# Fox-attention trunk kernel: residual kept token-major in one tile, x loading folded into the first query projection, output projection and its evacuation rewritten

A Trainium2 kernel in Tile, reviewed for correctness before it was run.

## The reference

~~~python
import jax, jax.numpy as jnp
from jax import lax
import numpy as np
D_MODEL = 2048
BATCH = 1
SEQ = 256
DEPTH = 1
N_MIXERS = 4
HEAD_DIM = 128
N_HEADS = D_MODEL // HEAD_DIM
Q_BLOCK = 128
EPS = 1e-6
FOX_FGATE_BIAS = 2.0
MLA_Q_RANK = 512
MLA_KV_RANK = 512
MLA_NOPE = 128
MLA_ROPE = 64
MLA_V = 128
ROPE_THETA = 10000.0
SGU_CHUNK = 128
SGU_WIDTH = D_MODEL
SGU_GROUP_DIM = 128
SGU_GROUPS = SGU_WIDTH // SGU_GROUP_DIM
D_FF = 5632
CONV_WIDTH = 3
kernel_name = 'hybrid_interleaved_fox_mla_stickbreak_sgu'
def _n_layers_of(m):
    return len(range(m, DEPTH, N_MIXERS))
def rms_norm(x, gain):
    x32 = x.astype(jnp.float32)
    y = x32 * lax.rsqrt(jnp.mean(x32 * x32, axis=-1, keepdims=True) + EPS)
    return (y * gain.astype(jnp.float32)).astype(x.dtype)
def _sweep_query_blocks(block_fn, seq):
    out = lax.map(block_fn, jnp.arange(seq // Q_BLOCK))
    nb, b, qb, h, dv = out.shape
    return out.transpose(1, 0, 2, 3, 4).reshape(b, seq, h * dv)
def _causal_softmax(s, start, v):
    seq = s.shape[-1]
    q_pos = start + jnp.arange(Q_BLOCK)
    allowed = jnp.arange(seq)[None, :] <= q_pos[:, None]
    p = jax.nn.softmax(jnp.where(allowed, s, -jnp.inf), axis=-1)
    return jnp.einsum('bhqs,bshd->bqhd', p.astype(v.dtype), v)
def fox_mixer(h, w_in, b_f, q_gain, k_gain, w_out):
    bsz, seq, _ = h.shape
    hd = N_HEADS * HEAD_DIM
    q, k, v, f_logit = jnp.split(h @ w_in, [hd, 2 * hd, 3 * hd], axis=-1)
    q = rms_norm(q.reshape(bsz, seq, N_HEADS, HEAD_DIM), q_gain)
    k = rms_norm(k.reshape(bsz, seq, N_HEADS, HEAD_DIM), k_gain)
    v = v.reshape(bsz, seq, N_HEADS, HEAD_DIM)
    log_f = jax.nn.log_sigmoid(f_logit.astype(jnp.float32) + b_f.astype(jnp.float32))
    cum = jnp.cumsum(log_f, axis=1).transpose(0, 2, 1)
    scale = HEAD_DIM ** -0.5
    def block(i):
        start = i * Q_BLOCK
        qb = lax.dynamic_slice_in_dim(q, start, Q_BLOCK, axis=1)
        cq = lax.dynamic_slice_in_dim(cum, start, Q_BLOCK, axis=2)
        s = jnp.einsum('bqhd,bshd->bhqs', qb, k, preferred_element_type=jnp.float32) * scale
        s = s + (cq[..., :, None] - cum[:, :, None, :])
        return _causal_softmax(s, start, v)
    return _sweep_query_blocks(block, seq) @ w_out
def _rope_tables(positions):
    inv_freq = ROPE_THETA ** (-jnp.arange(0, MLA_ROPE, 2, dtype=jnp.float32) / MLA_ROPE)
    ang = positions.astype(jnp.float32)[..., None] * inv_freq
    return jnp.cos(ang)[:, :, None, :], jnp.sin(ang)[:, :, None, :]
def _apply_rope(x, cos, sin):
    x1, x2 = jnp.split(x.astype(jnp.float32), 2, axis=-1)
    return jnp.concatenate([x1 * cos - x2 * sin, x1 * sin + x2 * cos], axis=-1).astype(x.dtype)
def mla_mixer(h, positions, w_in, q_a_gain, kv_a_gain, w_q_b, w_kv_b, q_gain, k_gain, w_out):
    bsz, seq, _ = h.shape
    c_q, c_kv, k_rope = jnp.split(h @ w_in, [MLA_Q_RANK, MLA_Q_RANK + MLA_KV_RANK], axis=-1)
    q = (rms_norm(c_q, q_a_gain) @ w_q_b).reshape(bsz, seq, N_HEADS, MLA_NOPE + MLA_ROPE)
    kv = (rms_norm(c_kv, kv_a_gain) @ w_kv_b).reshape(bsz, seq, N_HEADS, MLA_NOPE + MLA_V)
    q_nope, q_rope = jnp.split(q, [MLA_NOPE], axis=-1)
    k_nope, v = jnp.split(kv, [MLA_NOPE], axis=-1)
    cos, sin = _rope_tables(positions)
    q_nope = rms_norm(q_nope, q_gain[:MLA_NOPE])
    k_nope = rms_norm(k_nope, k_gain[:MLA_NOPE])
    q_rope = _apply_rope(rms_norm(q_rope, q_gain[MLA_NOPE:]), cos, sin)
    k_rope = _apply_rope(rms_norm(k_rope[:, :, None, :], k_gain[MLA_NOPE:]), cos, sin)
    q = jnp.concatenate([q_nope, q_rope], axis=-1)
    k = jnp.concatenate([k_nope, jnp.broadcast_to(k_rope, (bsz, seq, N_HEADS, MLA_ROPE))], axis=-1)
    scale = (MLA_NOPE + MLA_ROPE) ** -0.5
    def block(i):
        start = i * Q_BLOCK
        qb = lax.dynamic_slice_in_dim(q, start, Q_BLOCK, axis=1)
        s = jnp.einsum('bqhd,bshd->bhqs', qb, k, preferred_element_type=jnp.float32) * scale
        return _causal_softmax(s, start, v)
    return _sweep_query_blocks(block, seq) @ w_out
def stick_breaking_mixer(h, w_in, q_gain, k_gain, w_out):
    bsz, seq, _ = h.shape
    hd = N_HEADS * HEAD_DIM
    q, k, v = jnp.split(h @ w_in, [hd, 2 * hd], axis=-1)
    q = rms_norm(q.reshape(bsz, seq, N_HEADS, HEAD_DIM), q_gain)
    k = rms_norm(k.reshape(bsz, seq, N_HEADS, HEAD_DIM), k_gain)
    v = v.reshape(bsz, seq, N_HEADS, HEAD_DIM)
    scale = HEAD_DIM ** -0.5
    def block(i):
        start = i * Q_BLOCK
        qb = lax.dynamic_slice_in_dim(q, start, Q_BLOCK, axis=1)
        z = jnp.einsum('bqhd,bshd->bhqs', qb, k, preferred_element_type=jnp.float32) * scale
        q_pos = start + jnp.arange(Q_BLOCK)
        strict = jnp.arange(seq)[None, :] < q_pos[:, None]
        log_keep = jnp.where(strict, -jax.nn.softplus(z), 0.0)
        after = lax.cumsum(log_keep, axis=3, reverse=True) - log_keep
        a = jnp.where(strict, jnp.exp(jax.nn.log_sigmoid(z) + after), 0.0)
        return jnp.einsum('bhqs,bshd->bqhd', a.astype(v.dtype), v)
    return _sweep_query_blocks(block, seq) @ w_out
def sgu_mixer(h, w_in, v_gain, w_s, b_s, w_out):
    bsz, seq, _ = h.shape
    u, vv = jnp.split(jax.nn.gelu(h @ w_in), 2, axis=-1)
    vv = rms_norm(vv, v_gain)
    n_chunks = seq // SGU_CHUNK
    vv = vv.reshape(bsz, n_chunks, SGU_CHUNK, SGU_GROUPS, SGU_GROUP_DIM)
    causal = jnp.tril(jnp.ones((SGU_CHUNK, SGU_CHUNK), dtype=bool))
    ws = jnp.where(causal[None], w_s, 0.0).astype(vv.dtype)
    mixed = jnp.einsum('gts,bnsgc->bntgc', ws, vv) + b_s.T[:, :, None]
    return (u * mixed.reshape(bsz, seq, SGU_WIDTH)) @ w_out
def conv_ffn(h, w_up, conv_w, conv_b, w_down):
    seq = h.shape[1]
    up = h @ w_up
    padded = jnp.pad(up, ((0, 0), (CONV_WIDTH - 1, 0), (0, 0)))
    y = conv_b + conv_w[0] * padded[:, 0:seq]
    for tap in range(1, CONV_WIDTH):
        y = y + conv_w[tap] * padded[:, tap:tap + seq]
    gate, val = jnp.split(y, 2, axis=-1)
    return (jax.nn.silu(gate) * val) @ w_down
def setup_inputs(seed: int = 0) -> dict:
    key = jax.random.key(seed)
    ks = iter(list(jax.random.split(key, 32)))
    def w(shape, fan_in):
        return jax.random.normal(next(ks), shape, jnp.float32) * fan_in ** -0.5
    def gain(shape):
        return 1.0 + 0.1 * jax.random.normal(next(ks), shape, jnp.float32)
    n_a, n_b, n_c, n_d = (_n_layers_of(m) for m in range(N_MIXERS))
    hd = N_HEADS * HEAD_DIM
    x = jax.random.normal(next(ks), (BATCH, SEQ, D_MODEL), jnp.float32)
    offset = jax.random.randint(next(ks), (BATCH, 1), 0, 4096, dtype=jnp.int32)
    positions = offset + jnp.arange(SEQ, dtype=jnp.int32)[None, :]
    return {
        'x': x,
        'positions': positions,
        'mix_norm': gain((DEPTH, D_MODEL)),
        'ffn_norm': gain((DEPTH, D_MODEL)),
        'fox_w_in': w((n_a, D_MODEL, 3 * hd + N_HEADS), D_MODEL),
        'fox_b_f': FOX_FGATE_BIAS + 0.5 * jax.random.normal(next(ks), (n_a, N_HEADS), jnp.float32),
        'fox_q_gain': gain((n_a, HEAD_DIM)),
        'fox_k_gain': gain((n_a, HEAD_DIM)),
        'fox_w_out': w((n_a, hd, D_MODEL), hd),
        'mla_w_in': w((n_b, D_MODEL, MLA_Q_RANK + MLA_KV_RANK + MLA_ROPE), D_MODEL),
        'mla_q_a_gain': gain((n_b, MLA_Q_RANK)),
        'mla_kv_a_gain': gain((n_b, MLA_KV_RANK)),
        'mla_w_q_b': w((n_b, MLA_Q_RANK, N_HEADS * (MLA_NOPE + MLA_ROPE)), MLA_Q_RANK),
        'mla_w_kv_b': w((n_b, MLA_KV_RANK, N_HEADS * (MLA_NOPE + MLA_V)), MLA_KV_RANK),
        'mla_q_gain': gain((n_b, MLA_NOPE + MLA_ROPE)),
        'mla_k_gain': gain((n_b, MLA_NOPE + MLA_ROPE)),
        'mla_w_out': w((n_b, N_HEADS * MLA_V, D_MODEL), N_HEADS * MLA_V),
        'sb_w_in': w((n_c, D_MODEL, 3 * hd), D_MODEL),
        'sb_q_gain': gain((n_c, HEAD_DIM)),
        'sb_k_gain': gain((n_c, HEAD_DIM)),
        'sb_w_out': w((n_c, hd, D_MODEL), hd),
        'sgu_w_in': w((n_d, D_MODEL, 2 * SGU_WIDTH), D_MODEL),
        'sgu_v_gain': gain((n_d, SGU_WIDTH)),
        'sgu_w_s': w((n_d, SGU_GROUPS, SGU_CHUNK, SGU_CHUNK), SGU_CHUNK),
        'sgu_b_s': gain((n_d, SGU_GROUPS, SGU_CHUNK)),
        'sgu_w_out': w((n_d, SGU_WIDTH, D_MODEL), SGU_WIDTH),
        'ffn_w_up': w((DEPTH, D_MODEL, 2 * D_FF), D_MODEL),
        'ffn_conv_w': w((DEPTH, CONV_WIDTH, 2 * D_FF), CONV_WIDTH),
        'ffn_conv_b': 0.01 * jax.random.normal(next(ks), (DEPTH, 2 * D_FF), jnp.float32),
        'ffn_w_down': w((DEPTH, D_FF, D_MODEL), D_FF),
    }
def reference(x, positions, mix_norm, ffn_norm,
              fox_w_in, fox_b_f, fox_q_gain, fox_k_gain, fox_w_out,
              mla_w_in, mla_q_a_gain, mla_kv_a_gain, mla_w_q_b, mla_w_kv_b,
              mla_q_gain, mla_k_gain, mla_w_out,
              sb_w_in, sb_q_gain, sb_k_gain, sb_w_out,
              sgu_w_in, sgu_v_gain, sgu_w_s, sgu_b_s, sgu_w_out,
              ffn_w_up, ffn_conv_w, ffn_conv_b, ffn_w_down):
    h = x
    for i in range(DEPTH):
        m, j = i % N_MIXERS, i // N_MIXERS
        a = rms_norm(h, mix_norm[i])
        if m == 0:
            mixed = fox_mixer(a, fox_w_in[j], fox_b_f[j], fox_q_gain[j], fox_k_gain[j], fox_w_out[j])
        elif m == 1:
            mixed = mla_mixer(a, positions, mla_w_in[j], mla_q_a_gain[j], mla_kv_a_gain[j],
                              mla_w_q_b[j], mla_w_kv_b[j], mla_q_gain[j], mla_k_gain[j], mla_w_out[j])
        elif m == 2:
            mixed = stick_breaking_mixer(a, sb_w_in[j], sb_q_gain[j], sb_k_gain[j], sb_w_out[j])
        else:
            mixed = sgu_mixer(a, sgu_w_in[j], sgu_v_gain[j], sgu_w_s[j], sgu_b_s[j], sgu_w_out[j])
        h = h + mixed
        h = h + conv_ffn(rms_norm(h, ffn_norm[i]), ffn_w_up[i], ffn_conv_w[i], ffn_conv_b[i], ffn_w_down[i])
    return h
_drawn_inputs = setup_inputs
def setup_inputs(seed=0):
    import zlib
    import numpy as np
    out = dict(_drawn_inputs(seed))
    spreads = {}
    factors = {'ffn_conv_b': 8.0}
    for name, (base, spread) in spreads.items():
        noise = np.random.default_rng([zlib.crc32(name.encode()), seed]).standard_normal(out[name].shape)
        drawn = base * np.exp(spread * noise) if base else spread * noise
        out[name] = __import__('jax').numpy.asarray(drawn.astype(out[name].dtype))
    for name, factor in factors.items():
        out[name] = (out[name] * factor).astype(out[name].dtype)
    return out
~~~

## The kernel before

This version passed the check below.

~~~python
from collections import deque
from contextlib import ExitStack
import concourse.bass as bass
import concourse.tile as tile
from concourse import mybir
from concourse.masks import make_identity
from concourse._compat import with_exitstack
F32 = mybir.dt.float32
F32R = mybir.dt.float32r
AF = mybir.ActivationFunctionType
ALU = mybir.AluOpType
AX = mybir.AxisListType
P = 128
S = 256
NT = S // P
D = 2048
KT = D // P
HD = 128
NH = 16
FF = 5632
FT = FF // P
EPS = 1e-6
FILL = -3.0e38
WEL = 2048
HEL = 1024
HBUF = 5
LAG_P = 3
LAG_V = 5
@with_exitstack
def trunk_kernel(
    ctx: ExitStack,
    tc: tile.TileContext,
    x: bass.AP,
    mix_norm: bass.AP,
    ffn_norm: bass.AP,
    w_in: bass.AP,
    b_f: bass.AP,
    q_gain: bass.AP,
    k_gain: bass.AP,
    w_out: bass.AP,
    w_up: bass.AP,
    conv_w: bass.AP,
    conv_b: bass.AP,
    w_down: bass.AP,
    out: bass.AP,
):
    nc = tc.nc
    PSUM = bass.MemoryType.PSUM
    const = ctx.enter_context(tc.tile_pool(name="const", bufs=1))
    wraw = ctx.enter_context(tc.tile_pool(name="wraw", bufs=4))
    whi = ctx.enter_context(tc.tile_pool(name="whi", bufs=HBUF))
    wlo = ctx.enter_context(tc.tile_pool(name="wlo", bufs=HBUF))
    ps = ctx.enter_context(tc.tile_pool(name="ps", bufs=4, space=PSUM))
    dram = ctx.enter_context(tc.tile_pool(name="dram", bufs=1, space=bass.MemoryType.DRAM))
    def bank(name, tag="sm"):
        return ps.tile([P, 512], F32, tag=tag, name=name)
    bg = deque()
    def nop():
        pass
    def tick():
        if bg:
            bg.popleft()()
    ones = const.tile([P, 1], F32, name="ones")
    nc.gpsimd.memset(ones, 1.0)
    ident = const.tile([P, P], F32, name="ident")
    make_identity(nc, ident)
    rows_m = const.tile([16, P], F32, name="rows_m")
    nc.sync.dma_start(rows_m, mix_norm[0].rearrange("(k p) -> k p", p=P))
    gmix = const.tile([P, KT], F32, name="gmix")
    pg = bank("pg")
    nc.tensor.transpose(pg[:, 0:KT], rows_m, ident[0:KT, 0:KT])
    nc.vector.tensor_copy(gmix, pg[:, 0:KT])
    gains = const.tile([P, 18], F32, name="gains")
    def other_gains():
        pg = bank("pg2")
        nc.tensor.transpose(pg[:, 0:18], rows, ident[0:18, 0:18])
        nc.vector.tensor_copy(gains, pg[:, 0:18])
        nc.vector.tensor_scalar(
            gains[:, 16:17], gains[:, 16:17], HD ** -0.5, None, op0=ALU.mult
        )
    bg.append(other_gains)
    neghalf = const.tile([P, 16], F32, name="neghalf")
    nc.gpsimd.memset(neghalf, -0.5)
    upper = const.tile([P, P], F32, name="upper")
    nc.gpsimd.memset(upper, 1.0)
    nc.gpsimd.affine_select(
        out=upper, in_=upper, compare_op=ALU.is_ge, fill=0.0,
        base=0, pattern=[[1, P]], channel_multiplier=-1,
    )
    rows = const.tile([18, P], F32, name="rows")
    nc.gpsimd.dma_start(rows[0:16, :], ffn_norm[0].rearrange("(k p) -> k p", p=P))
    nc.gpsimd.dma_start(rows[16:17, :], q_gain)
    nc.gpsimd.dma_start(rows[17:18, :], k_gain)
    bfb = const.tile([P, NH], F32, name="bfb")
    nc.gpsimd.dma_start(bfb, b_f.to_broadcast([P, NH]))
    def split_load(srcs, kk, n, name, dma=None):
        raw = wraw.tile([P, WEL], F32, tag="raw", name=f"raw_{name}")
        rv = raw[:, 0 : kk * n].rearrange("p (k n) -> p k n", n=n)
        for lo_c, hi_c, src in srcs:
            (dma or nc.sync).dma_start(rv[:, :, lo_c:hi_c], src)
        hv, lv = [], []
        step = max(1, HEL // n)
        for j in range(0, kk, step):
            w = min(step, kk - j)
            hi = whi.tile([P, HEL], F32R, tag="hi", name=f"hi_{name}_{j}")
            lo = wlo.tile([P, HEL], F32R, tag="lo", name=f"lo_{name}_{j}")
            src = raw[:, j * n : (j + w) * n]
            nc.scalar.copy(hi[:, 0 : w * n], src)
            nc.vector.tensor_tensor(
                lo[:, 0 : w * n], src, hi[:, 0 : w * n].bitcast(F32), op=ALU.subtract
            )
            hv += [hi[:, i * n : (i + 1) * n] for i in range(w)]
            lv += [lo[:, i * n : (i + 1) * n] for i in range(w)]
        return hv, lv
    acts = ctx.enter_context(tc.tile_pool(name="acts", bufs=1))
    xT = acts.tile([P, KT, S], F32, tag="resT", name="xT")
    xs = [acts.tile([P, 2, S], F32R, tag=f"as{k}", name=f"xs{k}") for k in range(KT)]
    rx = const.tile([P, NT], F32, name="rx")
    def rsqrt_mean(dst, ssq, n_mean, cols):
        nc.vector.tensor_scalar(
            dst, ssq, 1.0 / n_mean, EPS, op0=ALU.mult, op1=ALU.add
        )
        nc.gpsimd.tensor_tensor(dst, dst, neghalf[:, 0:cols], op=ALU.pow)
    xv = x.rearrange("o (t p) d -> p (o t) d", p=P)
    xn = []
    for c in range(4):
        xc = acts.tile([P, NT, 512], F32, tag=f"os{c}", name=f"xn{c}")
        w = 256 if c == 0 else 512
        for b in range(0, 512, w):
            nc.scalar.dma_start(xc[:, :, b : b + w], xv[:, :, c * 512 + b : c * 512 + b + w])
        xn.append(xc)
    warm = const.tile([P, 1], F32, name="warm")
    nc.scalar.copy(warm, ones)
    xcopies = []
    for kp in range(KT // 2):
        pt = bank(f"xt{kp}", "mm" if kp in (2, 4) else "sm")
        for j in range(2):
            for t in range(NT):
                k = 2 * kp + j
                nc.tensor.transpose(
                    pt[:, j * S + t * P : j * S + (t + 1) * P],
                    xn[k // 4][:, t, (k % 4) * P : (k % 4 + 1) * P], ident,
                )
        for j in range(2):
            k = 2 * kp + j
            src = pt[:, j * S : (j + 1) * S]
            g = gmix[:, k : k + 1]
            nc.scalar.activation(xs[k][:, 0, :], src, AF.Copy, scale=g)
            nc.vector.scalar_tensor_tensor(
                xs[k][:, 1, :], src, g, xs[k][:, 0, :].bitcast(F32),
                op0=ALU.mult, op1=ALU.subtract,
            )
        keep = (nc.scalar.copy, nc.vector.tensor_copy)[kp % 2]
        xcopies.append(lambda kp=kp, pt=pt, keep=keep: keep(
            xT[:, 2 * kp : 2 * kp + 2, :], pt.rearrange("p (k s) -> p k s", s=S)
        ))
        if kp >= 4 and kp < 6:
            xcopies.pop(0)()
    def x_stats():
        for f in xcopies:
            f()
        ssx = const.tile([P, NT, 4], F32, name="ssx")
        sqx = acts.tile([P, 512], F32, tag="os4", name="sqx")
        for t in range(NT):
            for c in range(4):
                nc.scalar.activation(
                    sqx, xn[c][:, t, :], AF.Square, accum_out=ssx[:, t, c : c + 1]
                )
        nc.vector.tensor_reduce(rx, ssx, axis=AX.X, op=ALU.add)
        rsqrt_mean(rx, rx, D, NT)
    os_ = [None] * NH
    cum = const.tile([P, NT, NH], F32, name="cum")
    wi = w_in[0].rearrange("(k p) c -> p k c", p=P)
    hp_ = ctx.enter_context(tc.tile_pool(name="hp", bufs=2))
    hT = xT
    hs = []
    hs_new = lambda: [acts.tile([P, 2, S], F32R, tag=f"as{k}", name=f"hs{k}") for k in range(KT)]
    ssq = const.tile([P, S], F32, name="ssq")
    def mm_run(run):
        for o, hv, lv, a, first, last in run:
            nc.tensor.matmul(o[:, 0:512], lhsT=hv, rhs=a.rearrange("p a s -> p (a s)"), start=first, stop=False)
        for o, hv, lv, a, first, last in run:
            nc.tensor.matmul(o[:, 0:S], lhsT=lv, rhs=a[:, 0, :], start=False, stop=last)
    wo = w_out[0].rearrange("(k p) c -> p k c", p=P)
    def out_part(pts, b, k0, kk):
        for kb in range(0, kk, 4):
            kn = min(4, kk - kb)
            hv, lv = split_load(
                [(0, 512, wo[:, k0 + kb : k0 + kb + kn, b * 512 : (b + 1) * 512])], kn, 512, f"o{b}_{k0 + kb}"
            )
            mm_run([
                (pts[i], hv[j][:, i * P : (i + 1) * P], lv[j][:, i * P : (i + 1) * P],
                 os_[k], k == 8, k == (1 if b == 0 else 7))
                for j, k in enumerate(range(k0 + kb, k0 + kb + kn)) for i in range(4)
            ])
            for _ in range(0, kn, 2):
                tick()
    def out_evac(pts, b):
        for i in range(4):
            k = 4 * b + i
            t = hp_.tile([P, S], F32, tag="ht", name=f"ht{k}")
            nc.scalar.copy(t, pts[i][:, S:512])
            nc.vector.tensor_tensor(t, pts[i][:, 0:S], t, op=ALU.add)
            nc.vector.tensor_tensor(hT[:, k, :], hT[:, k, :], t, op=ALU.add)
            g = gains[:, k : k + 1]
            nc.scalar.activation(hs[k][:, 0, :], hT[:, k, :], AF.Copy, scale=g)
            nc.vector.scalar_tensor_tensor(
                hs[k][:, 1, :], hT[:, k, :], g, hs[k][:, 0, :].bitcast(F32),
                op0=ALU.mult, op1=ALU.subtract,
            )
            sq = hp_.tile([P, S], F32, tag="hsq", name=f"hsq{k}")
            nc.scalar.activation(sq, hT[:, k, :], AF.Square)
            if k == 0:
                nc.vector.tensor_copy(ssq, sq)
            else:
                nc.vector.tensor_tensor(ssq, ssq, sq, op=ALU.add)
    with tc.tile_pool(name="att", bufs=2) as att, tc.tile_pool(name="ckp", bufs=1) as ckp:
        scr = dram.tile([NH, S], F32, name="scr")
        def chunk(cols, n, kbs, name):
            pts = [bank(f"pq{name}_{t}", "mm") for t in range(NT)]
            k0 = 0
            for bi, kk in enumerate(kbs):
                srcs = [
                    (a, a + w, wi[:, k0 : k0 + kk, c : c + w]) for a, c, w in cols
                ]
                hv, lv = split_load(srcs, kk, n, f"{name}_{bi}")
                for j in range(kk):
                    k = k0 + j
                    for t in range(NT):
                        o = pts[t][:, 0:n]
                        ah = xs[k][:, 0, t * P : (t + 1) * P]
                        al = xs[k][:, 1, t * P : (t + 1) * P]
                        nc.tensor.matmul(o, lhsT=ah, rhs=hv[j], start=(k == 0), stop=False)
                        nc.tensor.matmul(o, lhsT=ah, rhs=lv[j], start=False, stop=False)
                        nc.tensor.matmul(o, lhsT=al, rhs=hv[j], start=False, stop=(k == KT - 1))
                    if (k + 1) % (2 if n > 256 else 4) == 0:
                        tick()
                k0 += kk
            return pts
        def kblocks(n):
            kk = 8 if n <= 256 else 4
            r, left = [], KT
            while left:
                r.append(min(kk, left))
                left -= r[-1]
            return r
        def forget(pts, off):
            z = att.tile([P, NT, NH], F32, tag="fz", name="fz", bufs=1)
            for t in range(NT):
                nc.vector.scalar_tensor_tensor(
                    z[:, t, :], pts[t][:, off : off + NH], rx[:, t : t + 1], bfb,
                    op0=ALU.mult, op1=ALU.add,
                )
            e = att.tile([P, NT, NH], F32, tag="fe", name="fe", bufs=1)
            nc.scalar.activation(e, z, AF.Abs)
            nc.scalar.activation(e, e, AF.Exp, scale=-1.0)
            u = att.tile([P, NT, NH], F32, tag="fu", name="fu", bufs=1)
            nc.vector.tensor_scalar(u, e, 1.0, None, op0=ALU.add)
            ln = att.tile([P, NT, NH], F32, tag="fl", name="fl", bufs=1)
            nc.scalar.activation(ln, u, AF.Ln)
            d = att.tile([P, NT, NH], F32, tag="fd", name="fd", bufs=1)
            nc.vector.scalar_tensor_tensor(
                d, u, -1.0, e, op0=ALU.add, op1=ALU.subtract
            )
            nc.vector.reciprocal(u, u)
            nc.vector.tensor_tensor(d, d, u, op=ALU.mult)
            nc.vector.tensor_tensor(ln, ln, d, op=ALU.subtract)
            nc.vector.tensor_scalar(z, z, 0.0, None, op0=ALU.min)
            nc.vector.tensor_tensor(z, z, ln, op=ALU.subtract)
            return z
        def cumulate(z):
            pc = bank("pcum")
            ones_b = ckp.tile([P, P], F32, name="ones_b")
            nc.gpsimd.memset(ones_b, 1.0)
            nc.tensor.matmul(pc[:, 0:NH], lhsT=upper, rhs=z[:, 0, :], start=True, stop=True)
            nc.tensor.matmul(pc[:, NH : 2 * NH], lhsT=ones_b, rhs=z[:, 0, :], start=True, stop=False)
            nc.tensor.matmul(pc[:, NH : 2 * NH], lhsT=upper, rhs=z[:, 1, :], start=False, stop=True)
            nc.vector.tensor_copy(cum.rearrange("p t h -> p (t h)"), pc[:, 0 : 2 * NH])
        def cumulate_T():
            pct = bank("pcumT")
            for t in range(NT):
                nc.tensor.transpose(pct[0:NH, t * P : (t + 1) * P], cum[:, t, :], ident)
            cumT = ckp.tile([NH, S], F32, name="cumT")
            nc.vector.tensor_copy(cumT, pct[0:NH, 0:S])
            nc.gpsimd.dma_start(scr, cumT)
        def qk_evac(pts, nh, name):
            sb = att.tile([P, NT, 4 * HD], F32, tag=f"{name}sb", name=f"{name}sb", bufs=2 if name == "v" else 1)
            for t in range(NT):
                nc.scalar.activation(
                    sb[:, t, 0 : nh * HD], pts[t][:, 0 : nh * HD], AF.Copy,
                    scale=rx[:, t : t + 1],
                )
            return sb
        def qk_norm(sb, i, nh, grp):
            ss = att.tile([P, NT, 4], F32, tag=f"ss{i}", name=f"ss{i}_{grp}")
            for t in range(NT):
                sq = att.tile([P, 4 * HD], F32, tag="sq", name=f"sq{grp}_{i}{t}", bufs=1)
                b = sb[:, t, 0 : nh * HD]
                nc.vector.tensor_tensor(sq[:, 0 : nh * HD], b, b, op=ALU.mult)
                nc.vector.tensor_reduce(
                    ss[:, t, 0:nh],
                    sq[:, 0 : nh * HD].rearrange("p (h d) -> p h d", d=HD),
                    axis=AX.X, op=ALU.add,
                )
            v = ss[:, :, 0:nh]
            nc.vector.tensor_scalar(v, v, 1.0 / HD, EPS, op0=ALU.mult, op1=ALU.add)
            nc.gpsimd.tensor_tensor(
                v, v, neghalf[:, 0 : 2 * nh].rearrange("p (t h) -> p t h", t=NT), op=ALU.pow
            )
            for t in range(NT):
                for h in range(nh):
                    nc.vector.tensor_scalar(
                        sb[:, t, h * HD : (h + 1) * HD], sb[:, t, h * HD : (h + 1) * HD],
                        ss[:, t, h : h + 1], None, op0=ALU.mult,
                    )
        def qk_turn(sb, i, nh, grp):
            tT = att.tile([P, 4, S], F32, tag=f"T{i}", name=f"T{i}_{grp}", bufs=1)
            def pair(hp, w):
                pt = bank(f"pT{i}_{grp}_{hp}")
                for h in range(w):
                    for t in range(NT):
                        nc.tensor.transpose(
                            pt[:, h * S + t * P : h * S + (t + 1) * P],
                            sb[:, t, (hp + h) * HD : (hp + h + 1) * HD], ident,
                        )
                nc.scalar.activation(
                    tT[:, hp : hp + w, :],
                    pt[:, 0 : w * S].rearrange("p (h s) -> p h s", s=S),
                    AF.Copy, scale=gains[:, 16 + i : 17 + i],
                )
            return tT, [
                (lambda hp=hp: pair(hp, min(2, nh - hp))) for hp in range(0, nh, 2)
            ]
        def scores(hh, h, qT, kT, ckB):
            bias = att.tile([P, 3 * P], F32, tag="bias", name=f"bias{hh}")
            nc.gpsimd.tensor_scalar(
                bias[:, 0:P], ckB[:, h, 0:P], -1.0, cum[:, 0, hh : hh + 1],
                op0=ALU.mult, op1=ALU.add,
            )
            nc.gpsimd.tensor_scalar(
                bias[:, P : 3 * P], ckB[:, h, :], -1.0, cum[:, 1, hh : hh + 1],
                op0=ALU.mult, op1=ALU.add,
            )
            for a in (0, 2 * P):
                nc.gpsimd.affine_select(
                    out=bias[:, a : a + P], in_=bias[:, a : a + P], compare_op=ALU.is_ge,
                    fill=FILL, base=0, pattern=[[-1, P]], channel_multiplier=1,
                )
            sc = bank(f"sc{hh}")
            nc.tensor.matmul(sc[:, 0:P], lhsT=qT[:, h, 0:P], rhs=kT[:, h, 0:P], start=True, stop=True)
            nc.tensor.matmul(sc[:, P : 3 * P], lhsT=qT[:, h, P:S], rhs=kT[:, h, :], start=True, stop=True)
            s = att.tile([P, 3 * P], F32, tag="s", name=f"s{hh}", bufs=4)
            st = att.tile([P, 4], F32, tag="st", name=f"st{hh}", bufs=4)
            segs = ((0, P), (P, 3 * P))
            for i, (a, b) in enumerate(segs):
                nc.vector.tensor_tensor_reduce(
                    s[:, a:b], sc[:, a:b], bias[:, a:b], 1.0, FILL,
                    ALU.add, ALU.max, accum_out=st[:, i : i + 1],
                )
            nc.vector.tensor_scalar(st[:, 0:2], st[:, 0:2], -1.0, None, op0=ALU.mult)
            for i, (a, b) in enumerate(segs):
                nc.scalar.activation(
                    s[:, a:b], s[:, a:b], AF.Exp, bias=st[:, i : i + 1],
                    accum_out=st[:, 2 + i : 3 + i],
                )
            nc.vector.reciprocal(st[:, 2:4], st[:, 2:4])
            for i, (a, b) in enumerate(segs):
                nc.vector.tensor_scalar(
                    s[:, a:b], s[:, a:b], st[:, 2 + i : 3 + i], None, op0=ALU.mult
                )
            return s
        def turn_p(hh, s):
            pp = bank(f"pp{hh}")
            for i in range(3):
                nc.tensor.transpose(pp[:, i * P : (i + 1) * P], s[:, i * P : (i + 1) * P], ident)
            pT = att.tile([P, 3 * P], F32, tag="pT", name=f"pT{hh}")
            nc.vector.tensor_copy(pT, pp[:, 0 : 3 * P])
            return pT
        def mix_v(hh, h, pT, vsb):
            po = bank(f"po{hh}")
            nc.tensor.matmul(
                po[:, 0:S], lhsT=vsb[:, 0, h * HD : (h + 1) * HD], rhs=pT[:, 0:S],
                start=True, stop=False,
            )
            nc.tensor.matmul(
                po[:, P:S], lhsT=vsb[:, 1, h * HD : (h + 1) * HD], rhs=pT[:, S : 3 * P],
                start=False, stop=True,
            )
            if os_[hh] is None:
                pair = acts.tile([P, 2, 2, S], F32R, tag=f"os{hh // 2}", name=f"os{hh // 2}")
                os_[hh & ~1], os_[hh | 1] = pair[:, 0], pair[:, 1]
            nc.scalar.copy(os_[hh][:, 0, :], po[:, 0:S])
            nc.vector.tensor_tensor(
                os_[hh][:, 1, :], po[:, 0:S], os_[hh][:, 0, :].bitcast(F32), op=ALU.subtract
            )
        def attend_steps(g, h0, nh, qT, kT, vsb):
            st = {}
            def step(i):
                if i == 0:
                    st["ckB"] = ckB = att.tile([P, 4, S], F32, tag="ckB", name=f"ckB{g}", bufs=1)
                    nc.gpsimd.dma_start(
                        ckB[:, 0:nh, :].rearrange("p h s -> p (h s)"),
                        scr[h0 : h0 + nh, :].rearrange("h s -> (h s)").unsqueeze(0).to_broadcast([P, nh * S]),
                    )
                    return
                i -= 1
                if 0 <= i - LAG_V < nh:
                    h = i - LAG_V
                    mix_v(h0 + h, h, st["p", h], vsb)
                if 0 <= i - LAG_P < nh:
                    h = i - LAG_P
                    st["p", h] = turn_p(h0 + h, st["s", h])
                if i < nh:
                    st["s", i] = scores(h0 + i, i, qT, kT, st["ckB"])
            return [(lambda i=i: step(i)) for i in range(nh + LAG_V + 1)]
        groups = [(13, 3), (9, 4), (5, 4), (2, 3), (0, 2)]
        for g, (h0, nh) in enumerate(groups):
            n = nh * HD
            pq = chunk([(0, h0 * HD, n)], n, [1, 1, 2, 4, 4, 4] if g == 0 else kblocks(n), f"q{g}")
            if g == 0:
                x_stats()
            qsb = qk_evac(pq, nh, "q")
            qk_norm(qsb, 0, nh, g)
            qT, turns = qk_turn(qsb, 0, nh, g)
            bg.extend([nop] * max(0, 3 - len(bg)))
            bg.extend(turns)
            pk = chunk([(0, D + h0 * HD, n)], n, kblocks(n), f"k{g}")
            ksb = qk_evac(pk, nh, "k")
            qk_norm(ksb, 1, nh, g)
            kT, turns = qk_turn(ksb, 1, nh, g)
            bg.extend([nop] * 3)
            bg.extend(turns)
            nf = NH if g == 0 else 0
            pv = chunk([(0, 2 * D + h0 * HD, n + nf)], n + nf, kblocks(n), f"v{g}")
            if g == 0:
                z = forget(pv, n)
                bg.extend([nop] * 2)
                bg.append(lambda: cumulate(z))
                bg.append(cumulate_T)
                bg.extend([nop] * 2)
            vsb = qk_evac(pv, nh, "v")
            bg.extend(attend_steps(g, h0, nh, qT, kT, vsb))
        hs += hs_new()
        pb = [bank(f"po_0_{i}", "mm") for i in range(4)]
        out_part(pb, 0, 8, 8)
        out_part(pb, 0, 2, 6)
        while bg:
            tick()
    out_part(pb, 0, 0, 2)
    out_evac(pb, 0)
    for b in range(1, 4):
        pts = [bank(f"po_{b}_{i}", ("mm", "sm")[b % 2]) for i in range(4)]
        out_part(pts, b, 8, 8)
        out_part(pts, b, 0, 8)
        out_evac(pts, b)
    gp = ctx.enter_context(tc.tile_pool(name="gp", bufs=3))
    fp = ctx.enter_context(tc.tile_pool(name="fp", bufs=1))
    crow = [fp.tile([2 * FT, P], F32, name=f"crow{j}") for j in range(4)]
    for j in range(3):
        nc.gpsimd.dma_start(crow[j], conv_w[0, j].rearrange("(f p) -> f p", p=P))
    nc.gpsimd.dma_start(crow[3], conv_b[0].rearrange("(f p) -> f p", p=P))
    convp = fp.tile([P, 4, 2 * FT], F32, name="convp")
    def conv_turn():
        for j in range(4):
            pc = bank(f"pconv{j}")
            nc.tensor.transpose(pc[:, 0 : 2 * FT], crow[j], ident[0 : 2 * FT, 0 : 2 * FT])
            nc.vector.tensor_copy(convp[:, j, :], pc[:, 0 : 2 * FT])
    rh = const.tile([P, NT], F32, name="rh")
    rhB = const.tile([P, S], F32, name="rhB")
    def rstd_h():
        pr = bank("prh")
        for t in range(NT):
            nc.tensor.matmul(pr[:, t : t + 1], lhsT=ssq[:, t * P : (t + 1) * P], rhs=ones, start=True, stop=True)
        nc.vector.tensor_scalar(rh, pr[:, 0:NT], 1.0 / D, EPS, op0=ALU.mult, op1=ALU.add)
        nc.gpsimd.tensor_tensor(rh, rh, neghalf[:, 0:NT], op=ALU.pow)
    def spread_rstd():
        prb = bank("prb")
        for t in range(NT):
            nc.tensor.matmul(
                prb[:, t * P : (t + 1) * P], lhsT=rh[:, t : t + 1].to_broadcast([P, P]), rhs=ident,
                start=True, stop=True,
            )
        nc.vector.tensor_copy(rhB, prb[:, 0:S])
    def turn_h(t, q):
        pt = bank(f"phn{t}_{q}")
        for j in range(4):
            nc.tensor.transpose(
                pt[:, j * P : (j + 1) * P], hT[:, 4 * q + j, t * P : (t + 1) * P], ident
            )
        nc.any.tensor_copy(hn[q][:, t, :], pt)
    bg.extend([nop, conv_turn, rstd_h, nop, nop, spread_rstd])
    bg.extend([(lambda t=t, q=q: turn_h(t, q)) for t in range(NT) for q in range(4)])
    hn = [acts.tile([P, NT, 512], F32, tag=f"os{c}", name=f"hn{c}") for c in range(4)]
    NPAD = 6
    pads = [fp.tile([P, S + 2], F32, name=f"pad{j}") for j in range(NPAD)]
    for j in range(NPAD):
        nc.gpsimd.memset(pads[j][:, 0:2], 0.0)
    npad = [0]
    wu = w_up[0].rearrange("(k p) c -> p k c", p=P)
    wd = w_down[0].rearrange("(k p) c -> p k c", p=P)
    def conv(pt, f, name):
        t = fp.tile([P, S], F32, tag="ut", name=f"ut{name}", bufs=2)
        nc.scalar.copy(t, pt[:, S:512])
        nc.vector.tensor_tensor(t, pt[:, 0:S], t, op=ALU.add)
        pad = pads[npad[0] % NPAD]
        npad[0] += 1
        nc.vector.tensor_tensor(pad[:, 2 : S + 2], t, rhB, op=ALU.mult)
        y = fp.tile([P, S], F32, tag="y", name=f"y{name}", bufs=4)
        nc.scalar.activation(
            y, pad[:, 0:S], AF.Identity, bias=convp[:, 3, f : f + 1], scale=convp[:, 0, f : f + 1]
        )
        for j in (1, 2):
            nc.vector.scalar_tensor_tensor(
                y, pad[:, j : j + S], convp[:, j, f : f + 1], y, op0=ALU.mult, op1=ALU.add
            )
        return y
    def gtile(b):
        m = b % 7
        if m < 4:
            return acts.tile([P, 2, 2, S], F32R, tag=f"os{4 + m}", name=f"gt{b}")
        return gp.tile([P, 2, 2, S], F32R, tag="g", name=f"gt{b}")
    def up_half(b, c0, name):
        pts = [bank(f"p{name}{b}_{i}", ("mm", "sm")[i // 2]) for i in range(4)]
        for kb in range(4):
            src = wu[:, kb * 4 : kb * 4 + 4, c0 + b * 512 : c0 + (b + 1) * 512]
            hv, lv = split_load([(0, 512, src)], 4, 512, f"{name}{b}_{kb}")
            mm_run([
                (pts[i], hv[j][:, i * P : (i + 1) * P], lv[j][:, i * P : (i + 1) * P],
                 hs[k], k == 0, k == KT - 1)
                for j, k in enumerate(range(kb * 4, kb * 4 + 4)) for i in range(4)
            ])
            tick()
            tick()
        return pts
    def up_block(b):
        sgs = []
        for i, pt in enumerate(up_half(b, 0, "ug")):
            f = 4 * b + i
            yg = conv(pt, f, f"g{f}")
            sg = fp.tile([P, S], F32, tag="sg", name=f"sg{f}", bufs=5)
            nc.scalar.activation(sg, yg, AF.Silu)
            sgs.append(sg)
        gts = []
        for i, pt in enumerate(up_half(b, FF, "uv")):
            f = 4 * b + i
            if i % 2 == 0:
                gpair = gtile(f // 2)
            yv = conv(pt, FT + f, f"v{f}")
            nc.vector.tensor_tensor(yv, sgs[i], yv, op=ALU.mult)
            gt = gpair[:, i % 2]
            nc.scalar.copy(gt[:, 0, :], yv)
            nc.vector.tensor_tensor(gt[:, 1, :], yv, gt[:, 0, :].bitcast(F32), op=ALU.subtract)
            gts.append(gt)
        return gts
    outv = out.rearrange("o (t p) d -> p (o t) d", p=P)
    def down(s, f0, gts, last):
        nk = len(gts)
        for c in range(4):
            pts = [bank(f"pd{s}_{c}_{t}", ("mm", "sm")[t]) for t in range(NT)]
            k0 = 0
            while k0 < nk:
                kk = min(4, nk - k0)
                hv, lv = split_load(
                    [(0, 512, wd[:, f0 + k0 : f0 + k0 + kk, c * 512 : (c + 1) * 512])],
                    kk, 512, f"d{s}_{c}_{k0}",
                )
                for j in range(kk):
                    k = k0 + j
                    for t in range(NT):
                        gh = gts[k][:, 0, t * P : (t + 1) * P]
                        gl = gts[k][:, 1, t * P : (t + 1) * P]
                        nc.tensor.matmul(pts[t], lhsT=gh, rhs=hv[j], start=(k == 0), stop=False)
                        nc.tensor.matmul(pts[t], lhsT=gh, rhs=lv[j], start=False, stop=False)
                        nc.tensor.matmul(pts[t], lhsT=gl, rhs=hv[j], start=False, stop=(k == nk - 1))
                k0 += kk
            for t in range(NT):
                hc = hn[c][:, t, :]
                nc.vector.tensor_tensor(hc, hc, pts[t], op=ALU.add)
                if last:
                    nc.sync.dma_start(outv[:, t, c * 512 : (c + 1) * 512], hc)
    f0 = 0
    for s, nb in enumerate([3, 3, 3, 2]):
        gts = []
        for b in range(nb):
            gts += up_block(f0 // 4 + b)
        while bg:
            tick()
        down(s, f0, gts, s == 3)
        f0 += 4 * nb
_INS = [
    "x", "mix_norm", "ffn_norm", "fox_w_in", "fox_b_f", "fox_q_gain", "fox_k_gain",
    "fox_w_out", "ffn_w_up", "ffn_conv_w", "ffn_conv_b", "ffn_w_down",
]
def kernel(**inputs):
    import numpy as _np
    import concourse.bacc as _bacc
    import concourse.tile as _tile
    from concourse import mybir as _mybir
    from concourse.bass_utils import run_bass_kernel_spmd as _run
    nc = _bacc.Bacc("TRN2", target_bir_lowering=False, num_devices=1)
    arrays, args = {}, []
    for name in _INS:
        a = _np.ascontiguousarray(inputs[name])
        arrays[f"in_{name}"] = a
        args.append(
            nc.dram_tensor(f"in_{name}", a.shape, _mybir.dt.from_np(a.dtype), kind="ExternalInput").ap()
        )
    o = nc.dram_tensor("out_0", (1, S, D), _mybir.dt.float32, kind="ExternalOutput").ap()
    with _tile.TileContext(nc, schedule_with_timeline_sim=True) as tc:
        trunk_kernel(tc, *args, o)
    r = _run(nc, [arrays], core_ids=[0])
    return r.results[0]["out_0"]
~~~

## The change

The change keeps the residual in natural token-major layout in one tile, `res`, from the load of x to the final store. The transposed copy `xT`/`hT`, the `xn`/`hn` tiles and the late transposes back all go away. Loading and transposing x is interleaved with the first query projection, and the x statistics move into the first key projection so the tensor engine starts earlier. The output projection now yields `[token, 512]` blocks that add straight into `res`. The mean-square sums come from ScalarE accumulator outputs, and the transposes to feature-major `hs` run as background steps.

~~~diff
--- before.py
+++ after.py
@@ -64,9 +64,9 @@
     nc.gpsimd.memset(ones, 1.0)
     ident = const.tile([P, P], F32, name="ident")
     make_identity(nc, ident)
     rows_m = const.tile([16, P], F32, name="rows_m")
-    nc.sync.dma_start(rows_m, mix_norm[0].rearrange("(k p) -> k p", p=P))
+    nc.scalar.dma_start(rows_m, mix_norm[0].rearrange("(k p) -> k p", p=P))
     gmix = const.tile([P, KT], F32, name="gmix")
     pg = bank("pg")
     nc.tensor.transpose(pg[:, 0:KT], rows_m, ident[0:KT, 0:KT])
     nc.vector.tensor_copy(gmix, pg[:, 0:KT])
@@ -112,112 +112,111 @@
             hv += [hi[:, i * n : (i + 1) * n] for i in range(w)]
             lv += [lo[:, i * n : (i + 1) * n] for i in range(w)]
         return hv, lv
     acts = ctx.enter_context(tc.tile_pool(name="acts", bufs=1))
-    xT = acts.tile([P, KT, S], F32, tag="resT", name="xT")
+    res = acts.tile([P, NT, D], F32, tag="resT", name="res")
     xs = [acts.tile([P, 2, S], F32R, tag=f"as{k}", name=f"xs{k}") for k in range(KT)]
     rx = const.tile([P, NT], F32, name="rx")
     def rsqrt_mean(dst, ssq, n_mean, cols):
         nc.vector.tensor_scalar(
             dst, ssq, 1.0 / n_mean, EPS, op0=ALU.mult, op1=ALU.add
         )
         nc.gpsimd.tensor_tensor(dst, dst, neghalf[:, 0:cols], op=ALU.pow)
     xv = x.rearrange("o (t p) d -> p (o t) d", p=P)
-    xn = []
-    for c in range(4):
-        xc = acts.tile([P, NT, 512], F32, tag=f"os{c}", name=f"xn{c}")
-        w = 256 if c == 0 else 512
-        for b in range(0, 512, w):
-            nc.scalar.dma_start(xc[:, :, b : b + w], xv[:, :, c * 512 + b : c * 512 + b + w])
-        xn.append(xc)
+    def x_load(i):
+        nc.sync.dma_start(res[:, :, i * 256 : (i + 1) * 256], xv[:, :, i * 256 : (i + 1) * 256])
     warm = const.tile([P, 1], F32, name="warm")
     nc.scalar.copy(warm, ones)
-    xcopies = []
-    for kp in range(KT // 2):
-        pt = bank(f"xt{kp}", "mm" if kp in (2, 4) else "sm")
+    zeros = const.tile([P, 256], F32, name="zeros")
+    nc.vector.memset(zeros, 0.0)
+    pw = bank("pw")
+    for i in range(2):
+        nc.tensor.matmul(pw[:, 0:256], lhsT=zeros[:, 0:P], rhs=zeros, start=True, stop=True)
+    def turn(kp, dst, gain, name):
+        pt = bank(name, "mm" if dst is xs else "sm")
         for j in range(2):
             for t in range(NT):
                 k = 2 * kp + j
                 nc.tensor.transpose(
                     pt[:, j * S + t * P : j * S + (t + 1) * P],
-                    xn[k // 4][:, t, (k % 4) * P : (k % 4 + 1) * P], ident,
+                    res[:, t, k * P : (k + 1) * P], ident,
                 )
         for j in range(2):
             k = 2 * kp + j
             src = pt[:, j * S : (j + 1) * S]
-            g = gmix[:, k : k + 1]
-            nc.scalar.activation(xs[k][:, 0, :], src, AF.Copy, scale=g)
+            g = gain[:, k : k + 1]
+            nc.scalar.activation(dst[k][:, 0, :], src, AF.Copy, scale=g)
             nc.vector.scalar_tensor_tensor(
-                xs[k][:, 1, :], src, g, xs[k][:, 0, :].bitcast(F32),
+                dst[k][:, 1, :], src, g, dst[k][:, 0, :].bitcast(F32),
                 op0=ALU.mult, op1=ALU.subtract,
             )
-        keep = (nc.scalar.copy, nc.vector.tensor_copy)[kp % 2]
-        xcopies.append(lambda kp=kp, pt=pt, keep=keep: keep(
-            xT[:, 2 * kp : 2 * kp + 2, :], pt.rearrange("p (k s) -> p k s", s=S)
-        ))
-        if kp >= 4 and kp < 6:
-            xcopies.pop(0)()
+    def x_turn(kp):
+        turn(kp, xs, gmix, f"xt{kp}")
+    def x_step(k):
+        if k % 2:
+            kp = (k + 1) // 2
+            if kp + 1 < KT // 2:
+                x_load(kp + 1)
+            if kp < KT // 2:
+                x_turn(kp)
+    sums = const.tile([P, NT, 4], F32, name="sums")
+    def square(sq, t, c):
+        nc.scalar.activation(
+            sq, res[:, t, c * 512 : (c + 1) * 512], AF.Square, accum_out=sums[:, t, c : c + 1]
+        )
+    def rms(dst):
+        nc.vector.tensor_reduce(dst, sums, axis=AX.X, op=ALU.add)
+        rsqrt_mean(dst, dst, D, NT)
     def x_stats():
-        for f in xcopies:
-            f()
-        ssx = const.tile([P, NT, 4], F32, name="ssx")
-        sqx = acts.tile([P, 512], F32, tag="os4", name="sqx")
+        sqx = wlo.tile([P, HEL], F32R, tag="lo", name="sqx").bitcast(F32)[:, 0:512]
         for t in range(NT):
             for c in range(4):
-                nc.scalar.activation(
-                    sqx, xn[c][:, t, :], AF.Square, accum_out=ssx[:, t, c : c + 1]
-                )
-        nc.vector.tensor_reduce(rx, ssx, axis=AX.X, op=ALU.add)
-        rsqrt_mean(rx, rx, D, NT)
+                square(sqx, t, c)
+        rms(rx)
     os_ = [None] * NH
     cum = const.tile([P, NT, NH], F32, name="cum")
     wi = w_in[0].rearrange("(k p) c -> p k c", p=P)
     hp_ = ctx.enter_context(tc.tile_pool(name="hp", bufs=2))
-    hT = xT
     hs = []
     hs_new = lambda: [acts.tile([P, 2, S], F32R, tag=f"as{k}", name=f"hs{k}") for k in range(KT)]
-    ssq = const.tile([P, S], F32, name="ssq")
     def mm_run(run):
         for o, hv, lv, a, first, last in run:
             nc.tensor.matmul(o[:, 0:512], lhsT=hv, rhs=a.rearrange("p a s -> p (a s)"), start=first, stop=False)
         for o, hv, lv, a, first, last in run:
             nc.tensor.matmul(o[:, 0:S], lhsT=lv, rhs=a[:, 0, :], start=False, stop=last)
     wo = w_out[0].rearrange("(k p) c -> p k c", p=P)
-    def out_part(pts, b, k0, kk):
+    def mm_t(pts, a, hv, lv, first, last):
+        for t in range(NT):
+            ah = a[:, 0, t * P : (t + 1) * P]
+            al = a[:, 1, t * P : (t + 1) * P]
+            nc.tensor.matmul(pts[t], lhsT=ah, rhs=hv, start=first, stop=False)
+            nc.tensor.matmul(pts[t], lhsT=ah, rhs=lv, start=False, stop=False)
+            nc.tensor.matmul(pts[t], lhsT=al, rhs=hv, start=False, stop=last)
+    def out_part(pts, c, k0, kk, end):
         for kb in range(0, kk, 4):
             kn = min(4, kk - kb)
             hv, lv = split_load(
-                [(0, 512, wo[:, k0 + kb : k0 + kb + kn, b * 512 : (b + 1) * 512])], kn, 512, f"o{b}_{k0 + kb}"
-            )
-            mm_run([
-                (pts[i], hv[j][:, i * P : (i + 1) * P], lv[j][:, i * P : (i + 1) * P],
-                 os_[k], k == 8, k == (1 if b == 0 else 7))
-                for j, k in enumerate(range(k0 + kb, k0 + kb + kn)) for i in range(4)
-            ])
-            for _ in range(0, kn, 2):
-                tick()
-    def out_evac(pts, b):
-        for i in range(4):
-            k = 4 * b + i
-            t = hp_.tile([P, S], F32, tag="ht", name=f"ht{k}")
-            nc.scalar.copy(t, pts[i][:, S:512])
-            nc.vector.tensor_tensor(t, pts[i][:, 0:S], t, op=ALU.add)
-            nc.vector.tensor_tensor(hT[:, k, :], hT[:, k, :], t, op=ALU.add)
-            g = gains[:, k : k + 1]
-            nc.scalar.activation(hs[k][:, 0, :], hT[:, k, :], AF.Copy, scale=g)
-            nc.vector.scalar_tensor_tensor(
-                hs[k][:, 1, :], hT[:, k, :], g, hs[k][:, 0, :].bitcast(F32),
-                op0=ALU.mult, op1=ALU.subtract,
-            )
-            sq = hp_.tile([P, S], F32, tag="hsq", name=f"hsq{k}")
-            nc.scalar.activation(sq, hT[:, k, :], AF.Square)
-            if k == 0:
-                nc.vector.tensor_copy(ssq, sq)
-            else:
-                nc.vector.tensor_tensor(ssq, ssq, sq, op=ALU.add)
+                [(0, 512, wo[:, k0 + kb : k0 + kb + kn, c * 512 : (c + 1) * 512])], kn, 512, f"o{c}_{k0 + kb}"
+            )
+            for j in range(kn):
+                k = k0 + kb + j
+                mm_t(pts, os_[k], hv[j], lv[j], k == 8, k == end)
+                if k % 2 == 1:
+                    tick()
+    def out_evac(pts, c):
+        for t in range(NT):
+            hc = res[:, t, c * 512 : (c + 1) * 512]
+            nc.vector.tensor_tensor(hc, hc, pts[t], op=ALU.add)
+            sq = hp_.tile([P, 512], F32, tag="hsq", name=f"hsq{c}_{t}")
+            square(sq, t, c)
+        bg.extend([
+            nop,
+            (lambda kp=2 * c: turn(kp, hs, gains, f"ht{kp}")),
+            (lambda kp=2 * c + 1: turn(kp, hs, gains, f"ht{kp}")),
+        ])
     with tc.tile_pool(name="att", bufs=2) as att, tc.tile_pool(name="ckp", bufs=1) as ckp:
         scr = dram.tile([NH, S], F32, name="scr")
-        def chunk(cols, n, kbs, name):
+        def chunk(cols, n, kbs, name, step=None):
             pts = [bank(f"pq{name}_{t}", "mm") for t in range(NT)]
             k0 = 0
             for bi, kk in enumerate(kbs):
                 srcs = [
@@ -225,8 +224,10 @@
                 ]
                 hv, lv = split_load(srcs, kk, n, f"{name}_{bi}")
                 for j in range(kk):
                     k = k0 + j
+                    if step:
+                        step(k)
                     for t in range(NT):
                         o = pts[t][:, 0:n]
                         ah = xs[k][:, 0, t * P : (t + 1) * P]
                         al = xs[k][:, 1, t * P : (t + 1) * P]
@@ -415,17 +416,31 @@
             return [(lambda i=i: step(i)) for i in range(nh + LAG_V + 1)]
         groups = [(13, 3), (9, 4), (5, 4), (2, 3), (0, 2)]
         for g, (h0, nh) in enumerate(groups):
             n = nh * HD
-            pq = chunk([(0, h0 * HD, n)], n, [1, 1, 2, 4, 4, 4] if g == 0 else kblocks(n), f"q{g}")
+            qd = {}
+            def q_done():
+                qsb = qk_evac(qd["p"], nh, "q")
+                qk_norm(qsb, 0, nh, g)
+                qd["T"], turns = qk_turn(qsb, 0, nh, g)
+                bg.extend([nop] * max(0, 3 - len(bg)))
+                bg.extend(turns)
+            def q_late(k):
+                if k == 4:
+                    x_stats()
+                    q_done()
+            cq, ck = [(0, h0 * HD, n)], [(0, D + h0 * HD, n)]
             if g == 0:
-                x_stats()
-            qsb = qk_evac(pq, nh, "q")
-            qk_norm(qsb, 0, nh, g)
-            qT, turns = qk_turn(qsb, 0, nh, g)
-            bg.extend([nop] * max(0, 3 - len(bg)))
-            bg.extend(turns)
-            pk = chunk([(0, D + h0 * HD, n)], n, kblocks(n), f"k{g}")
+                x_load(0)
+                x_turn(0)
+                x_load(1)
+                qd["p"] = chunk(cq, n, [1, 1] + [2] * 7, f"q{g}", x_step)
+                pk = chunk(ck, n, kblocks(n), f"k{g}", q_late)
+            else:
+                qd["p"] = chunk(cq, n, kblocks(n), f"q{g}")
+                q_done()
+                pk = chunk(ck, n, kblocks(n), f"k{g}")
+            qT = qd["T"]
             ksb = qk_evac(pk, nh, "k")
             qk_norm(ksb, 1, nh, g)
             kT, turns = qk_turn(ksb, 1, nh, g)
             bg.extend([nop] * 3)
@@ -440,21 +455,22 @@
                 bg.extend([nop] * 2)
             vsb = qk_evac(pv, nh, "v")
             bg.extend(attend_steps(g, h0, nh, qT, kT, vsb))
         hs += hs_new()
-        pb = [bank(f"po_0_{i}", "mm") for i in range(4)]
-        out_part(pb, 0, 8, 8)
-        out_part(pb, 0, 2, 6)
+        pb = [[bank(f"po_{c}_{t}", "mm") for t in range(NT)] for c in range(2)]
+        for c in range(2):
+            out_part(pb[c], c, 8, 8, 1)
+            out_part(pb[c], c, 2, 6, 1)
         while bg:
             tick()
-    out_part(pb, 0, 0, 2)
-    out_evac(pb, 0)
-    for b in range(1, 4):
-        pts = [bank(f"po_{b}_{i}", ("mm", "sm")[b % 2]) for i in range(4)]
-        out_part(pts, b, 8, 8)
-        out_part(pts, b, 0, 8)
-        out_evac(pts, b)
-    gp = ctx.enter_context(tc.tile_pool(name="gp", bufs=3))
+    for c in range(2):
+        out_part(pb[c], c, 0, 2, 1)
+        out_evac(pb[c], c)
+    for c in range(2, 4):
+        pts = [bank(f"po_{c}_{t}", "mm") for t in range(NT)]
+        out_part(pts, c, 8, 8, 7)
+        out_part(pts, c, 0, 8, 7)
+        out_evac(pts, c)
     fp = ctx.enter_context(tc.tile_pool(name="fp", bufs=1))
     crow = [fp.tile([2 * FT, P], F32, name=f"crow{j}") for j in range(4)]
     for j in range(3):
         nc.gpsimd.dma_start(crow[j], conv_w[0, j].rearrange("(f p) -> f p", p=P))
@@ -466,32 +482,18 @@
             nc.tensor.transpose(pc[:, 0 : 2 * FT], crow[j], ident[0 : 2 * FT, 0 : 2 * FT])
             nc.vector.tensor_copy(convp[:, j, :], pc[:, 0 : 2 * FT])
     rh = const.tile([P, NT], F32, name="rh")
     rhB = const.tile([P, S], F32, name="rhB")
-    def rstd_h():
-        pr = bank("prh")
-        for t in range(NT):
-            nc.tensor.matmul(pr[:, t : t + 1], lhsT=ssq[:, t * P : (t + 1) * P], rhs=ones, start=True, stop=True)
-        nc.vector.tensor_scalar(rh, pr[:, 0:NT], 1.0 / D, EPS, op0=ALU.mult, op1=ALU.add)
-        nc.gpsimd.tensor_tensor(rh, rh, neghalf[:, 0:NT], op=ALU.pow)
     def spread_rstd():
         prb = bank("prb")
         for t in range(NT):
             nc.tensor.matmul(
                 prb[:, t * P : (t + 1) * P], lhsT=rh[:, t : t + 1].to_broadcast([P, P]), rhs=ident,
                 start=True, stop=True,
             )
         nc.vector.tensor_copy(rhB, prb[:, 0:S])
-    def turn_h(t, q):
-        pt = bank(f"phn{t}_{q}")
-        for j in range(4):
-            nc.tensor.transpose(
-                pt[:, j * P : (j + 1) * P], hT[:, 4 * q + j, t * P : (t + 1) * P], ident
-            )
-        nc.any.tensor_copy(hn[q][:, t, :], pt)
-    bg.extend([nop, conv_turn, rstd_h, nop, nop, spread_rstd])
-    bg.extend([(lambda t=t, q=q: turn_h(t, q)) for t in range(NT) for q in range(4)])
-    hn = [acts.tile([P, NT, 512], F32, tag=f"os{c}", name=f"hn{c}") for c in range(4)]
+    rms(rh)
+    bg.extend([conv_turn, nop, spread_rstd])
     NPAD = 6
     pads = [fp.tile([P, S + 2], F32, name=f"pad{j}") for j in range(NPAD)]
     for j in range(NPAD):
         nc.gpsimd.memset(pads[j][:, 0:2], 0.0)
@@ -514,12 +516,9 @@
                 y, pad[:, j : j + S], convp[:, j, f : f + 1], y, op0=ALU.mult, op1=ALU.add
             )
         return y
     def gtile(b):
-        m = b % 7
-        if m < 4:
-            return acts.tile([P, 2, 2, S], F32R, tag=f"os{4 + m}", name=f"gt{b}")
-        return gp.tile([P, 2, 2, S], F32R, tag="g", name=f"gt{b}")
+        return acts.tile([P, 2, 2, S], F32R, tag=f"os{b % 8}", name=f"gt{b}")
     def up_half(b, c0, name):
         pts = [bank(f"p{name}{b}_{i}", ("mm", "sm")[i // 2]) for i in range(4)]
         for kb in range(4):
             src = wu[:, kb * 4 : kb * 4 + 4, c0 + b * 512 : c0 + (b + 1) * 512]
@@ -564,18 +563,12 @@
                     [(0, 512, wd[:, f0 + k0 : f0 + k0 + kk, c * 512 : (c + 1) * 512])],
                     kk, 512, f"d{s}_{c}_{k0}",
                 )
                 for j in range(kk):
-                    k = k0 + j
-                    for t in range(NT):
-                        gh = gts[k][:, 0, t * P : (t + 1) * P]
-                        gl = gts[k][:, 1, t * P : (t + 1) * P]
-                        nc.tensor.matmul(pts[t], lhsT=gh, rhs=hv[j], start=(k == 0), stop=False)
-                        nc.tensor.matmul(pts[t], lhsT=gh, rhs=lv[j], start=False, stop=False)
-                        nc.tensor.matmul(pts[t], lhsT=gl, rhs=hv[j], start=False, stop=(k == nk - 1))
+                    mm_t(pts, gts[k0 + j], hv[j], lv[j], k0 + j == 0, k0 + j == nk - 1)
                 k0 += kk
             for t in range(NT):
-                hc = hn[c][:, t, :]
+                hc = res[:, t, c * 512 : (c + 1) * 512]
                 nc.vector.tensor_tensor(hc, hc, pts[t], op=ALU.add)
                 if last:
                     nc.sync.dma_start(outv[:, t, c * 512 : (c + 1) * 512], hc)
     f0 = 0
~~~

## The check

The check is the build for the chip, then a run in the instruction-level simulator with its race detector on. The run must end, and the outputs must be finite and agree with the reference within bounds. The ways it can end:

A. it passes
B. a data race: two accesses to the same memory (SBUF, PSUM or DRAM) that nothing orders, a PSUM bank conflict among them
C. a semaphore race: a wait that different increments can meet, or an increment or clear that is not ordered with a wait and can change what the wait sees
D. deadlock or hang: instructions wait on each other for ever, whether the build finds the cycle, the simulator stops, or the run times out
E. NaN or inf turns up in an output or on the way
F. wrong values: finite, but they differ from the reference by more than the check allows
G. a read of memory that was never written or still holds another tile's data, or an access out of bounds
H. the build refuses the kernel: no space, an operand or instruction that the hardware rules do not allow, or a check of the builder such as low-precision accumulation
I. the chip stops the program with an error

## The review, before the run

**x load and transposes.** `x_load(i)` fills columns 256i to 256i+255 of `res`, and `turn(kp)` reads exactly columns 256kp to 256kp+255. Loads 0 and 1 are issued explicitly. At odd k, `x_step` has kp=(k+1)/2, issues load kp+1 and turns kp. Load 7 is issued at k=11 and turn 7 at k=13; k=15 does nothing. `xs[2kp]` is written at step 2kp−1, before its matmul at 2kp. `res` is fully written before `x_stats` reads it.

**"mm" banks (4).** First-write order is xt0, the two q banks, xt1 to xt7, then the two k banks. The q banks stay held until `q_done` at k=4 of the key chunk, so xt1 to xt7 cycle through the other two slots. The k banks take those slots once xt6 and xt7 are evacuated. The v banks take the q banks' slots. Four are live at most, with no cycle.

**`sqx` in the "lo" tag (5 slots).** It comes after the two lo tiles of key block 1. Earlier lo tiles are released by matmuls that do not depend on `rx`. Later lo tiles wait only for eight ScalarE squares over loaded data. No cycle. `.bitcast(F32)` is called on the tile itself, whereas elsewhere it is called on slices. Tiles already take `.rearrange` directly (`cum.rearrange`), so this should work.

**Statistics.** `sums` is used for x, then for h. The second set of accumulator writes follows `rms(rx)` in program order, and Tile tracks that write-after-read. Accumulator outputs overwrite, as `st[:, 2:4]` already relies on. `rms(rh)` follows all four `out_evac` calls, so all eight columns hold h sums.

**Background queue.** In the first key chunk, 3 nops and 2 turns enter at k=4, and six ticks remain (k=5 to 15). The queue is empty at the end of that chunk, as before, so later groups see identical queue states. `out_part` reads heads 8 and up with no fewer ticks behind them than before. Heads 2 to 5 are read after at least 4 ticks and heads 6 to 7 after at least 6. Heads 0 and 1 wait for `while bg: tick()`.

**Output projection.** `mm_t` uses `os_[k]` [d, token] as lhsT and the weight rows [d, 512] as rhs, which gives [token, 512] and matches `res[:, t, c*512:...]`. For c=0,1 the order is 8..15, 2..7, 0..1 with start at 8 and `end=1`. For c=2,3 it is 8..15, 0..7 with `end=7`. Each accumulation group has its own bank, so no start flag clears another's partial sum. The hi·hi, hi·lo and lo·hi terms are all present.

**`hs` readiness.** Entering the first up block the queue is [nop, ht6, ht7, conv_turn, nop, spread_rstd]. Two ticks follow each weight block, so `hs[12..15]` are traced before kb=3, and `convp` and `rhB` before `conv`. Two "sm" banks are held by the gate outputs; the other two cycle through ht6, ht7, pconv0-3 and prb. Each of these is evacuated without needing the held banks.

**Reuse.** `hs[k]` takes `xs[k]`'s slot after the last v chunk. `gtile` uses `os{b % 8}`; a stage makes at most six pairs, and gt8 reuses gt0's slot after `down(0)`. `res` is changed by `down` only after the transposes in program order, and Tile orders that.

**Space.** SBUF is nearly unchanged: `res` is 16 KiB like `xT`, `hsq` takes 2×2 KiB in place of four 1 KiB buffers, `zeros` replaces `ssq`, and `gp` is gone. The peak stays around 205 KiB of the roughly 208 KiB usable that the Trainium skill page "SBUF — State Buffer" gives, as in the passing version.

**Other.** `pw` is written by two closed groups and never read, which is harmless. DVE instructions have at most one PSUM tensor input. No use of `hT`, `hn`, `xn`, `ssq` or `gp` remains.

The least trusted place is `sqx`: a borrowed weight slot with a whole-tile bitcast.

A 89%, B 2%, C 1%, D 3%, E 1%, F 1%, G 1%, H 2%, I 0%.

Forecast: A

## The result

The version passed the check. It also gave the right result on a Trainium2 chip.

## Why

The pass and the chip result settle the outcome for the inputs run. The reasons below come from counting in the code; no run with a part left out is shown.

**Residual in one tile.** `res` holds x, then h, then the output. `x_load(i)` fills columns 256i to 256i+255, and `turn(kp)` reads `res[:, t, k * P : (k + 1) * P]` for k=2kp and 2kp+1, which are the same columns for i=kp. Load 7 is issued at k=11 and turn 7 at k=13, so `xs[14]` is written before its matmul at k=14. A turn placed one pair later would have put the matmul before the write in code order (not run).

**Read before the residual changes.** `x_stats()` reads all of `res` inside the first key chunk. The first update of `res`, `nc.vector.tensor_tensor(hc, hc, pts[t], op=ALU.add)` in `out_evac`, comes much later in code, and Tile orders it behind those reads. Block c is then turned as pairs 2c and 2c+1, queued only after both of its updates are traced. `while bg: tick()` before `down` puts every turn ahead of the next writes.

**Banks.** Tag "mm" has four slots. Its first writes run xt0, two q banks, xt1 to xt7, two k banks. The q banks stay held until `q_done()` at k=4 of the key chunk. In code, xt1 to xt7 come after the q banks' first write and before their evacuation, so they pass through the other two slots. Each is emptied by ScalarE and VectorE without needing a q bank. One more long-lived "mm" tile there would have tightened this to a single moving slot, and two more would have left none (not run).

**Accumulation.** The two early output blocks are open together, but `pb` is four separate banks. Each group starts at head 8 and ends at its `end`, 1 for c=0,1 and 7 for c=2,3. By the Trainium skill page "PSUM — Partial Sum Buffer", a start flag clears the written-bits of a whole bank on the quadrants written. By that page, two such open groups sharing a bank would have lost partial sums without an error (not run).

**Heads ready when read.** Once the last group's steps are queued after its v chunk, the queue holds one nop, one k turn and eight steps for heads 0 and 1. The last step of the group with heads 2 to 4 has already been popped. Heads 2 to 15 are therefore traced before `out_part` starts, and heads 0 and 1 are covered by `while bg: tick()`. An early block that began at head 0 would have met `os_[0]` while it was still `None` (not run).

**hs and the conv rows.** The first gate half starts with [nop, ht6, ht7, conv_turn, nop, spread_rstd] and takes two ticks per weight block. `hs[12]` to `hs[15]` are traced by the end of the second block, and the fourth block reads them. `convp` and `rhB` are traced by the end of the third, before `conv`.

**Shared sums.** `sums` serves x and then h. `rms(rx)` reads it before the h squares write it, and `rms(rh)` follows all four `out_evac` calls. The accumulator output must overwrite: had it added, `rh` would have carried the x sums as well.

**Borrowed slot.** `sqx` takes a "lo" slot behind the key chunk's first four lo tiles. Its slot comes from an earlier lo tile, which is freed by matmuls that do not need `rx`. Nothing reads `sqx`.

The evidence does not settle the margin in SBUF, any speed gain, or which slot each tile actually got.

## On a chip

A simulator pass leaves open whether the chip's Exp, Ln and Silu results and its F32R products follow the reference as closely as the simulator's do. The Trainium skill page "ScalarE: Activation LUTs" gives a measured exp error of up to 165 ULP. The chip run shown closes this for the inputs it used and says nothing about other inputs or about speed. The part about F32R rests on the code's hi/lo split alone, since nothing shown measures that format's rounding.

## The review in hindsight

The forecast was right. The deciding steps were the counts: the "mm" first-write order with the q banks held, the separate bank per accumulation group, and the queue state entering the first up block. Each names the tiles or the queue entries and closes a possible deadlock, lost sum or early read.

One step left its ground unsaid. "Heads 2 to 5 are read after at least 4 ticks" counts ticks available but not ticks needed; it holds by comparison with the earlier version, which passed and read those heads after 4 ticks from the same queue state. Replaying the queue through the five groups shows the need is zero: after the last v chunk only a nop, a k turn and the steps for heads 0 and 1 remain.

The choice of `sqx` as least trusted rested on its borrowed weight slot and on "this should work" for a whole-tile `.bitcast`, inferred from `.rearrange` on a tile. The build accepted both.

## What to carry to other kernels

When a change interleaves loading, transposing and a projection, list the first writes of each PSUM tag in code order and mark which tiles stay held, then check that a slot remains for the rest. When work runs from a background queue, replay the queue and compare the steps a read needs with the steps already popped; a count of ticks alone does not answer that. When one tile takes over several roles, match the column ranges of writer and reader and confirm that every old-value read precedes the first update in code.
